# A change to a kernel

A Trainium2 kernel in Tile. Each change is traced through the code before it is run; then its result is given, and at the end why.

## The inputs

From the reference program:

~~~python
D_MODEL = 1024
BATCH = 1
SEQ = 1024
DEPTH = 2
A_HEADS = 4
A_KEY_DIM = 128
A_VAL_DIM = 128
A_KEY_WIDTH = A_HEADS * A_KEY_DIM
A_WIDTH = A_HEADS * A_VAL_DIM
HGRN_CHUNK = 64
B_WIDTH = D_MODEL - A_WIDTH
B_BLOCKS = 8
B_BLOCK_DIM = B_WIDTH // B_BLOCKS
B_CONV = 4
RG_C = 8.0
C_HEADS = 16
C_HEAD_DIM = D_MODEL // C_HEADS
Q_BLOCK = 128
D_FF = 2816
FFN_CONV = 3
EPS = 1e-6
N_EVEN = (DEPTH + 1) // 2
N_ODD = DEPTH // 2
EVEN_SIZES = (A_KEY_WIDTH, A_KEY_WIDTH, A_WIDTH, A_WIDTH, B_WIDTH, B_WIDTH)
EVEN_IN = sum(EVEN_SIZES)
ODD_SIZES = (D_MODEL, D_MODEL, D_MODEL, C_HEADS)
ODD_IN = sum(ODD_SIZES)
kernel_name = 'hybrid_hgrn2_rglru_fox_convffn'
_drawn_inputs = setup_inputs
def setup_inputs(seed: int = 0) -> dict:
    key = jax.random.key(seed)
    ks = jax.random.split(key, 20)
    f32 = jnp.float32
    nrm = jax.random.normal
    a0 = jax.random.uniform(ks[11], (N_EVEN, B_WIDTH), f32, 0.9 ** (1.0 / RG_C), 0.999 ** (1.0 / RG_C))
    return {
        'x': nrm(ks[0], (BATCH, SEQ, D_MODEL), f32),
        'norm_gains': 1.0 + 0.1 * nrm(ks[1], (DEPTH, 4, D_MODEL), f32),
        'even_w_in': nrm(ks[2], (N_EVEN, D_MODEL, EVEN_IN), f32) * D_MODEL ** -0.5,
        'hgrn_lb_logits': 0.1 * nrm(ks[3], (DEPTH + 1, A_KEY_WIDTH), f32),
        'hgrn_norm': 1.0 + 0.1 * nrm(ks[4], (N_EVEN, A_WIDTH), f32),
        'rg_conv_w': nrm(ks[5], (N_EVEN, B_CONV, B_WIDTH), f32) * B_CONV ** -0.5,
        'rg_conv_b': 0.01 * nrm(ks[6], (N_EVEN, B_WIDTH), f32),
        'rg_wa': nrm(ks[7], (N_EVEN, B_BLOCKS, B_BLOCK_DIM, B_BLOCK_DIM), f32) * B_BLOCK_DIM ** -0.5,
        'rg_ba': 0.01 * nrm(ks[8], (N_EVEN, B_WIDTH), f32),
        'rg_wx': nrm(ks[9], (N_EVEN, B_BLOCKS, B_BLOCK_DIM, B_BLOCK_DIM), f32) * B_BLOCK_DIM ** -0.5,
        'rg_bx': 0.01 * nrm(ks[10], (N_EVEN, B_WIDTH), f32),
        'rg_lambda': jnp.log(a0) - jnp.log1p(-a0),
        'even_w_out': nrm(ks[12], (N_EVEN, A_WIDTH + B_WIDTH, D_MODEL), f32) * (A_WIDTH + B_WIDTH) ** -0.5,
        'odd_w_in': nrm(ks[13], (N_ODD, D_MODEL, ODD_IN), f32) * D_MODEL ** -0.5,
        'fox_f_bias': jax.random.uniform(ks[14], (N_ODD, C_HEADS), f32, 1.0, 5.0),
        'odd_w_out': nrm(ks[15], (N_ODD, D_MODEL, D_MODEL), f32) * D_MODEL ** -0.5,
        'ffn_w_up': nrm(ks[16], (DEPTH, D_MODEL, 2 * D_FF), f32) * D_MODEL ** -0.5,
        'ffn_conv_w': nrm(ks[17], (DEPTH, FFN_CONV, 2 * D_FF), f32) * FFN_CONV ** -0.5,
        'ffn_conv_b': 0.01 * nrm(ks[18], (DEPTH, 2 * D_FF), f32),
        'ffn_w_down': nrm(ks[19], (DEPTH, D_FF, D_MODEL), f32) * D_FF ** -0.5,
    }
def setup_inputs(seed=0):
    import zlib
    import numpy as np
    out = dict(_drawn_inputs(seed))
    spreads = {}
    factors = {'hgrn_lb_logits': 8.0, 'rg_ba': 34.946, 'rg_bx': 25.755, 'ffn_conv_b': 4.76}
    for name, (base, spread) in spreads.items():
        noise = np.random.default_rng([zlib.crc32(name.encode()), seed]).standard_normal(out[name].shape)
        drawn = base * np.exp(spread * noise) if base else spread * noise
        out[name] = __import__('jax').numpy.asarray(drawn.astype(out[name].dtype))
    for name, factor in factors.items():
        out[name] = (out[name] * factor).astype(out[name].dtype)
    return out
~~~

## The kernel

This version passes the check below. Parts that the changes do not touch are left out, as marked.

~~~python
from contextlib import ExitStack
import concourse.bass as bass
import concourse.tile as tile
from concourse import mybir
from concourse.masks import make_identity
from concourse._compat import with_exitstack
F32 = mybir.dt.float32
F32R = mybir.dt.float32r
I32 = mybir.dt.int32
BF16 = mybir.dt.bfloat16
U8 = mybir.dt.uint8
AF = mybir.ActivationFunctionType
# ... lines 13 to 16 left out
P = 128
D = 1024
T = 1024
KT = D // P
HT = 512
NH = T // HT
DFF = 2816
FT = DFF // P
EPS = 1e-6
NEG = -3.0e38
# ... lines 27 to 32 stand in the diff
def hybrid_kernel(
# ... lines 34 to 58 stand in the diff
    act, dve, pe, pool = nc.scalar, nc.vector, nc.tensor, nc.gpsimd
    const = ctx.enter_context(tc.tile_pool(name="const", bufs=1))
    dram = ctx.enter_context(tc.tile_pool(name="dram", bufs=1, space=DRAM))
    hpool = ctx.enter_context(tc.tile_pool(name="hpool", bufs=4))
# ... lines 63 to 65 left out
    wp = ctx.enter_context(tc.tile_pool(name="wp", bufs=4))
    small = ctx.enter_context(tc.tile_pool(name="small", bufs=3))
    psp = ctx.enter_context(tc.tile_pool(name="psp", bufs=2, space=PSUM))
    low = [False]
    def slot(name, shape=(P, D), dt=F32):
        return spool.tile(list(shape), dt, tag="s4", name=name)
    def half_slot(name, shape=(P, HT), dt=F32):
        return mpool.tile(list(shape), dt, tag="s2", name=name)
    def bank(name):
        return psp.tile([P, HT], F32, tag="b4", name=name, bufs=4)
    def pj():
        return psp.tile([P, HT], F32, tag="pj", name="pj")
    def tr():
        return psp.tile([P, 4, P], F32, tag="tr", name="tr")
    def scoped(name, bufs, space=None):
        kw = {} if space is None else {"space": space}
        return tc.tile_pool(name=name, bufs=bufs, reuse_waits="tile", **kw)
    x_rows = [x[0, t * P : (t + 1) * P, :] for t in range(8)]
    out_rows = [out[0, t * P : (t + 1) * P, :] for t in range(8)]
    mids = [
# ... lines 86 to 88 left out
    ident = const.tile([P, P], F32, name="ident")
    make_identity(nc, ident)
    def rsqrt(v, n, tagp):
        y = small.tile([P, n], F32, tag=f"ry{n}", name=f"ry_{tagp}")
        c = small.tile([P, n], F32, tag=f"rc{n}", name=f"rc_{tagp}")
        dve.tensor_scalar(
            out=y.bitcast(I32), in0=v.bitcast(I32), scalar1=-0.5, scalar2=float(0x5F3759DF),
            op0=ALU.mult, op1=ALU.add,
        )
        for _ in range(3):
            dve.tensor_tensor(out=c, in0=y, in1=y, op=ALU.mult)
            dve.scalar_tensor_tensor(out=c, in0=c, scalar=-0.5, in1=v, op0=ALU.mult, op1=ALU.mult)
            dve.scalar_tensor_tensor(out=y, in0=c, scalar=1.5, in1=y, op0=ALU.add, op1=ALU.mult)
        return y
# ... lines 103 to 111 left out
    def load_split(src, a, alloc=None):
        b = HT // a
        raw = rawp.tile([P, a, b], F32, tag="raw", name="raw")
        nc.sync.dma_start(out=raw, in_=src)
        if alloc is None:
            hl = wp.tile([P, 2, a, b], F32R, tag="hl", name="hl")
        else:
            hl = alloc([P, 2, a, b])
        act.copy(hl[:, 0], raw)
        (pool if low[0] else dve).tensor_tensor(out=hl[:, 1], in0=raw, in1=hl[:, 0].bitcast(F32), op=ALU.subtract)
        return hl
    def split(hi, lo, src):
        act.copy(hi, src)
        dve.tensor_tensor(out=lo, in0=src, in1=hi.bitcast(F32), op=ALU.subtract)
    def mm3(o, wh, wl, xh, xl, start, stop):
# ... lines 127 to 135 stand in the diff
            w = wt[k // 4]
            mm3(o, w[:, 0, k % 4], w[:, 1, k % 4], hh[:, k, :], hl[:, k, :], k == 0, k == KT - 1)
            yield
    def proj_cols(o, wt, h, half):
        for _ in proj_steps(o, wt, h, half):
            pass
    def new_h():
        return [
            tuple(hpool.tile([P, KT, HT], F32R, tag="hT", name=f"h{s}{i}") for s in "hl")
            for i in range(NH)
        ]
    def gain_bcast(l, i):
# ... lines 148 to 154 stand in the diff
        ss = small.tile([P, n], F32, tag=f"m{n}", name="ss")
        srcs = parts if isinstance(parts, list) else [parts]
        if len(srcs) == 2:
            dve.tensor_tensor(out=ss, in0=srcs[0], in1=srcs[1], op=ALU.add)
            dve.tensor_scalar(out=ss, in0=ss, scalar1=1.0 / D, scalar2=EPS, op0=ALU.mult, op1=ALU.add)
# ... lines 160 to 173 stand in the diff
                cs = slice(q * HT, (q + 1) * HT)
                dve.scalar_tensor_tensor(
                    out=hts[i][:, cs], in0=xts[i][:, cs], scalar=rs[:, i : i + 1], in1=g[q],
                    op0=ALU.mult, op1=ALU.mult,
                )
        return hts
    def turn_rows(ts, hts, h):
        for t, ht in zip(ts, hts):
            hh, hl = h[t // 4]
            c0 = (t % 4) * P
            for q in range(2):
                tp = tr()
                for k in range(4):
                    pe.transpose(tp[:, k, :], ht[:, (4 * q + k) * P : (4 * q + k + 1) * P], ident)
                split(hh[:, 4 * q : 4 * q + 4, c0 : c0 + P], hl[:, 4 * q : 4 * q + 4, c0 : c0 + P], tp)
    def pre_norm(ts, xts, g, h):
        turn_rows(ts, norm_rows(xts, g), h)
    def tok_proj(half, tiles, wsrc, xsrc, gpost, dst, tail, early, passes=((0, 1, 2, 3),), beside=None, part=None, kept={}):
# ... lines 192 to 204 left out
        acc = {tt: bank("dn") for tt in range(4)}
# ... lines 206 to 218 left out
        def gains(tts):
            for tt in tts:
                dve.tensor_tensor(out=y1[tt][:, HT:], in0=acc[tt], in1=gpost[1], op=ALU.mult)
        for ps in passes:
            if part:
                acc = dict(enumerate([pj(), pj()] + [tr().rearrange("p a b -> p (a b)") for _ in range(2)]))
                product(1, acc, [nk - 1])
            else:
                acc = {tt: bank("dn") for tt in ps}
# ... lines 228 to 231 left out
            for n in range(0, len(ps), 2):
                tts = ps[n : n + 2]
                xts = []
# ... lines 235 to 237 left out
                rs = moments(len(tts), [ss0[:, cols], ss1[:, cols]])
                if not early:
                    gains(tts)
                for i, tt in enumerate(tts):
                    xt = slot("xt")
# ... lines 243 to 254 left out
                tail([4 * half + tt for tt in tts], xts)
    def tail_to(hn, g):
        return lambda ts, xts: pre_norm(ts, xts, g, hn)
    def ffn(l, h, xsrc, dst, tail):
        gpost = gain_bcast(l, 3)
        cw = cws[l]
        for half in range(NH):
            acts = []
            for f in range(FT):
                low[0] = f < 4
# ... lines 265 to 271 stand in the diff
                    act.activation(
                        out=y, in_=u, func=AF.Identity, scale=cw[:, 2, c : c + 1], bias=cw[:, 3, c : c + 1]
                    )
                    for d in (1, 2):
                        wcol = cw[:, 2 - d, c : c + 1]
                        dve.scalar_tensor_tensor(
                            out=y[:, d:], in0=u[:, : HT - d], scalar=wcol, in1=y[:, d:],
                            op0=ALU.mult, op1=ALU.add,
                        )
                        if half:
                            dve.scalar_tensor_tensor(
                                out=y[:, :d], in0=halo[:, c, 2 - d :], scalar=wcol, in1=y[:, :d],
                                op0=ALU.mult, op1=ALU.add,
# ... lines 285 to 287 left out
                    conv.append(y)
                gt, vl = conv
                act.activation(out=gt, in_=gt, func=AF.Gelu_apprx_tanh)
                dve.tensor_tensor(out=gt, in0=gt, in1=vl, op=ALU.mult)
# ... lines 292 to 298 stand in the diff
            room = [hpool.tile([P, 4, 2, 1, HT], F32R, tag="hT", name="wk") for _ in range(4)]
            kept = {}
            def keep(k):
                if k < 16:
                    kept[k] = load_split(wsrc(k, 1), 1, lambda shape: room[k // 4][:, k % 4])
            tok_proj(half, acts, wsrc, xsrc, gpost, dst, tail, False, passes=PASSES, beside=keep, kept=kept)
# ... lines 305 to 321 stand in the diff
    later = []
    def after(n, fn):
        later.append([n, fn])
    def run_later(force=False):
        for it in later:
            it[0] -= 1
        while later:
            due = [it for it in later if force or it[0] <= 0]
            if not due:
                break
            for it in due:
# ... lines 333 to 356 stand in the diff
        dve.tensor_tensor(out=mx, in0=mx, in1=lbv[:, 2], op=ALU.max)
        ex = small.tile([P, 3, 4], F32, tag="ex", name="ex", bufs=1)
        for i in range(3):
            dve.tensor_tensor(out=ex[:, i], in0=lbv[:, i], in1=mx, op=ALU.subtract)
        act.activation(out=ex, in_=ex, func=AF.Exp)
        dve.tensor_tensor(out=mx, in0=ex[:, 0], in1=ex[:, 1], op=ALU.add)
        dve.tensor_tensor(out=mx, in0=mx, in1=ex[:, 2], op=ALU.add)
        dve.reciprocal(out=mx, in_=mx)
        dve.tensor_tensor(out=mx, in0=ex[:, 0], in1=mx, op=ALU.mult)
        for i, (a, b) in enumerate(((0.5, 0.5), (-0.5, 0.5), (0.5, -0.5))):
            dve.tensor_scalar(out=fgc[:, i], in0=mx, scalar1=a, scalar2=b, op0=ALU.mult, op1=ALU.add)
        for dst, src in ((hg, vec[:, 12:16]), (rba, vec[:, 36:40]), (rbx, vec[:, 40:44])):
            dve.tensor_scalar(out=dst, in0=src, scalar1=0.5, scalar2=None, op0=ALU.mult)
    def decay_vectors():
        lam = vec[:, 44:48]
        e = small.tile([P, 4], F32, tag="se", name="se", bufs=1)
        a1 = small.tile([P, 4], F32, tag="sa", name="sa", bufs=1)
        a2 = small.tile([P, 4], F32, tag="sb", name="sb", bufs=1)
        dve.scalar_tensor_tensor(out=e, in0=lam, scalar=-1.0, in1=lam, op0=ALU.mult, op1=ALU.min)
        act.activation(out=e, in_=e, func=AF.Exp)
        log1p_into(sph, e, a1, a2)
        dve.tensor_scalar(out=a1, in0=lam, scalar1=-1.0, scalar2=0.0, op0=ALU.mult, op1=ALU.max)
# ... lines 379 to 409 stand in the diff
        pool.affine_select(
            out=mtmp, in_=mtmp, pattern=[[64, 2], [1, 64]], compare_op=ALU.is_ge, fill=0.0,
            base=0, channel_multiplier=-1,
        )
        pool.affine_select(
            out=mtmp, in_=mtmp, pattern=[[-64, 2], [0, 64]], compare_op=ALU.is_ge, fill=0.0,
            base=0, channel_multiplier=1,
        )
        for i in range(4):
            dve.tensor_copy(mask[:, i, :], mtmp.rearrange("p a b -> p (a b)"))
        for z in scz:
            pool.memset(z, 0.0)
    def hgrn_blocks(hd):
        tiles = {}
        c0, c1, n1 = (fgc[:, i, hd : hd + 1] for i in range(3))
        prev = [None]
        def both(nm):
            if nm not in tiles:
# ... lines 428 to 434 stand in the diff
                decays(slice(0, 2))
        def decays(hs_):
            fg, k1, kh, b = (both(nm)[:, hs_].rearrange("p h c -> p (h c)") for nm in ("fg", "k1", "kh", "b"))
            n = hs_.stop - hs_.start
            dve.tensor_scalar(out=kh, in0=fg, scalar1=n1, scalar2=c1, op0=ALU.mult, op1=ALU.add)
            dve.tensor_scalar(out=fg, in0=fg, scalar1=c1, scalar2=c0, op0=ALU.mult, op1=ALU.add)
            act.activation(out=fg, in_=fg, func=AF.Ln)
            for i in range(n):
                cs = slice(i * HT, (i + 1) * HT)
                dve.tensor_tensor_scan(b[:, cs], rst, fg[:, cs], 0.0, ALU.mult, ALU.add)
            act.activation(out=fg, in_=b, func=AF.Exp)
            act.activation(out=k1, in_=b, func=AF.Exp, scale=-1.0)
            dve.tensor_tensor(out=k1, in0=k1, in1=kh, op=ALU.mult)
            b3 = b.rearrange("p (n c) -> p n c", c=64)
            dve.tensor_tensor(out=b3, in0=b3[:, :, 63:64].to_broadcast([P, 8 * n, 64]), in1=b3, op=ALU.subtract)
            act.activation(out=b, in_=b, func=AF.Exp)
            dve.tensor_tensor(out=kh, in0=kh, in1=b, op=ALU.mult)
            def turn(half):
                kT = tr()
                for i in range(4):
# ... lines 455 to 478 stand in the diff
            st = tr()
            for i in range(4):
                cs = slice(i * P, (i + 1) * P)
                pe.matmul(st[:, i, :], k1[:, cs], q[:, cs], start=True, stop=True)
            sc = scz[half]
            dve.copy_predicated(sc, mask, st)
            ups = [bank("u").rearrange("p (a b) -> p a b", b=P) for _ in range(2)]
            for n in range(8):
                r0 = 64 * (n % 2)
                pe.matmul(
                    ups[n % 2][:, n // 2, :], kt[r0 : r0 + 64, n // 2, :], v[r0 : r0 + 64, n // 2, :],
                    start=True, stop=True,
                )
            states = []
            for n in range(8):
                states.append(prev[0])
                if n % 4 == 0:
                    sg4 = half_slot("S", (P, 4, P))
                s = sg4[:, n % 4, :]
                u = ups[n % 2][:, n // 2, :]
                if prev[0] is None:
                    dve.tensor_copy(s, u)
                else:
                    dve.scalar_tensor_tensor(
                        out=s, in0=prev[0], scalar=fg[:, 64 * n + 63 : 64 * n + 64], in1=u,
                        op0=ALU.mult, op1=ALU.add,
                    )
                prev[0] = s
            after(8, lambda: combine(half, states))
        def combine(half, states):
            q, sg, sc = both("q")[:, half], both("sg")[:, half], scz[half]
            v = both("v")[:, half].rearrange("p (a b) -> p a b", b=P)
            om = bank("om").rearrange("p (a b) -> p a b", b=P)
            for i in range(4):
                pe.matmul(om[:, i, :], sc[:, i, :], v[:, i, :], start=True, stop=False, skip_group_check=True)
                for e2 in range(2):
# ... lines 515 to 517 left out
                    c0 = i * P + 64 * e2
# ... lines 519 to 524 left out
            ss = small.tile([P, 4], F32, tag="ss4", name="ss4")
            dve.tensor_reduce(out=ss, in_=on, axis=AX.X, op=ALU.add)
            dve.tensor_scalar(out=ss, in0=ss, scalar1=1.0 / P, scalar2=EPS, op0=ALU.mult, op1=ALU.add)
            rs = rsqrt(ss, 4, "hg")
            dve.tensor_tensor(out=on, in0=om, in1=rs.unsqueeze(2).to_broadcast([P, 4, P]), op=ALU.mult)
            def finish():
                oT = tr()
                for i in range(4):
                    pe.transpose(oT[:, i, :], on[:, i, :], ident)
                dve.scalar_tensor_tensor(
                    out=sg, in0=sg, scalar=1.0, in1=oT.rearrange("p a b -> p (a b)"), op0=ALU.add, op1=ALU.mult
                )
                m = mix[hd][half] = slot("mix", (P, 2, HT), F32R)
                g_c = hg[:, hd : hd + 1]
                act.mul(m[:, 0], sg, g_c)
                dve.scalar_tensor_tensor(
# ... lines 541 to 556 stand in the diff
                dve.scalar_tensor_tensor(
                    out=xf[:, d:], in0=o[:, : HT - d], scalar=wcol, in1=xf[:, d:], op0=ALU.mult, op1=ALU.add
                )
                if half:
                    dve.scalar_tensor_tensor(
                        out=xf[:, :d], in0=rh[:, c, 3 - d :], scalar=wcol, in1=xf[:, :d],
                        op0=ALU.mult, op1=ALU.add,
                    )
            if not half:
# ... lines 566 to 572 stand in the diff
            if not half:
                return
            ra, ix, a, w = (t.rearrange("p h c -> p (h c)") for t in (gas, gxs, xfs, ws))
            dve.scalar_tensor_tensor(out=ix, in0=ix, scalar=1.0, in1=a, op0=ALU.add, op1=ALU.mult)
            act.activation(out=a, in_=ra, func=AF.Exp, scale=spn[:, cc], bias=spn[:, cc])
            act.activation(out=ra, in_=ra, func=AF.Tanh, scale=sph[:, cc], bias=sph[:, cc])
            dve.tensor_tensor(out=w, in0=a, in1=a, op=ALU.mult)
            dve.scalar_tensor_tensor(out=w, in0=w, scalar=1.0, in1=ra, op0=ALU.add, op1=ALU.mult)
            act.activation(out=w, in_=w, func=AF.Sqrt)
# ... lines 582 to 637 stand in the diff
    tail = tail_to(h2, gain_bcast(0, 2))
# ... lines 639 to 649 stand in the diff
    zd = dram.tile([16, T], F32, tag="zd", name="zd")
    gs = {}
    def gate_setup():
# ... lines 653 to 666 stand in the diff
            base=0, channel_multiplier=-1,
        )
        pool.affine_select(
# ... lines 670 to 672 left out
        onr = gs["crs"][:, 4, :]
        pool.tensor_copy(onr, ones)
# ... lines 675 to 677 left out
    def gate_logits(half):
        wf = gs["wf"]
        o = pj()
        hh, hl = h3[half]
        for k in range(KT):
            pe.matmul(o, wf[:, k, :], hh[:, k, :], start=(k == 0), stop=False)
            pe.matmul(o, wf[:, k, :], hl[:, k, :], start=False, stop=(k == KT - 1))
        zt = half_slot("zt", (16, HT))
        act.copy(zt, o[32:48, :])
# ... lines 687 to 693 stand in the diff
        log1p_into(ls, e, s1, s2)
        dve.tensor_scalar(out=z, in0=z, scalar1=0.0, scalar2=None, op0=ALU.min)
        dve.scalar_tensor_tensor(out=ls, in0=ls, scalar=-2.0, in1=z, op0=ALU.mult, op1=ALU.add)
        dve.tensor_tensor_scan(s1, ones, ls, 0.0, ALU.mult, ALU.add)
    def gate_rows():
        s1, pfx, c, crs = gs["seg"][2], gs["seg"][6], gs["seg"][7], gs["crs"]
        off = pj()
        pe.matmul(off[:, 0:2], pfx, s1[:, P - 2 : P], start=True, stop=True)
        offs = small.tile([P, 1], F32, tag="offs", name="offs", bufs=1)
# ... lines 703 to 719 left out
        if (par, nm) not in bufs:
# ... lines 721 to 737 left out
    def evac_k(j, half, o):
        cs = slice(half * HT, (half + 1) * HT)
        k1, k2 = proj[j]["k"]
# ... lines 741 to 747 left out
    def evac_v(j, half, o):
        vT = half_slot("vT")
        act.copy(vT, o)
        vs = proj[j]["v"]
        def finish():
            t = tr() if j == 7 else pj().rearrange("p (a b) -> p a b", b=P)
            for i in range(4):
                pe.transpose(t[:, i, :], vT[:, i * P : (i + 1) * P], ident)
            kb = slice(4 * half, 4 * half + 4)
            for i in range(2):
                mine, oth = MINE[i], MINE[1 - i]
                split(vs[i][:, kb, mine], vs[i][:, kb, oth], t[:, :, mine])
            if half:
# ... lines 761 to 767 stand in the diff
        def fetch(nm):
# ... lines 769 to 775 stand in the diff
                fetch(nm)
        for nm, half in order:
            if nm not in ws:
                fetch(nm)
            o = bank("pr") if j == 0 and nm == "q" else pj()
            for _ in proj_steps(o, ws[nm], h3, half):
                run_later()
                yield
            EVAC[nm](j, half, o)
            if nm == "k" and half:
# ... lines 786 to 789 left out
        for nm, src in (("q", qa), ("k", ka)):
# ... lines 791 to 795 left out
    def attention():
        groups = [(j, i, g4) for j in range(8) for i, g4 in (GORD if j < 7 else GLAST)]
        units, pieces = [], []
        for gi, (j, i, g4) in enumerate(groups):
            first = len(units)
# ... lines 801 to 812 left out
        outs = {}
        pend = []
        def score(gi, b, c0):
            j, i, g4 = groups[gi]
            q1, q2 = (proj[j]["q"][n][i] for n in range(2))
            k1, k2 = (proj[j]["k"][n][i] for n in range(2))
            nk = (b + 1) * P
            qs = slice(b * P, nk)
            st = prs[gi].setdefault(b, {"lgs": []})
            if c0 == 0:
                st["nm"] = small.tile([P, 2], F32, tag="nm", name="nm", bufs=6)
                st["sm"] = small.tile([P, 2], F32, tag="sm", name="sm", bufs=6)
                st["p"] = slot("pl") if b >= 4 else half_slot("ps")
            nm, sm, p = st["nm"], st["sm"], st["p"]
# ... lines 827 to 866 left out
        def weigh_unit(gi, u, pt, n):
# ... lines 868 to 886 left out
            if last:
# ... lines 888 to 890 left out
                c0 = 256 * (g4 % 2)
                nc.sync.dma_start(out=od[j][g4 // 2][mine, c0 : c0 + 256], in_=ot[mine, :])
        at = 0
        for n in range(len(units) + 1):
            while at < len(pieces) and pieces[at][0] <= n:
                _, gi, b, c0 = pieces[at]
# ... lines 897 to 899 left out
            if n < len(units):
                yield groups[units[n][0]][0], "t", n
                pend.append(turn_unit(*units[n]))
            if len(pend) == 2 or n == len(units):
                yield groups[pend[0][0]][0], "w", n
                weigh_unit(*pend.pop(0))
    ms = [[None] * 8 for _ in range(NH)]
    part = []
    EARLY = 2
    def load_mix(half, j):
        m = ms[half][j] = slot("m1", (P, 2, HT), F32R)
        oj = rawp.tile([P, HT], F32, tag="raw", name="oj")
# ... lines 912 to 919 stand in the diff
        def fetch():
# ... lines 921 to 927 stand in the diff
            if k == 0:
                acc = [pj() for _ in range(2)]
            if len(ready) < len(turns):
                fetch()
            w, m = ready[n], ms[0][k]
            for i in range(2):
                ah, al = (m[:, e, (t0 + i) * P : (t0 + i + 1) * P] for e in range(2))
                mm3(acc[i], ah, al, w[:, 0, 0], w[:, 1, 0], k == 0, k == 6)
                yield
# ... lines 937 to 944 left out
        for _ in early_out():
# ... lines 946 to 950 left out
        for _ in range(n):
# ... lines 952 to 955 left out
    first = project(0, [(nm, half) for half in range(NH) for nm in "qkv"])
# ... lines 957 to 959 left out
    def tail_attention(ts, xts):
        hts = norm_rows(xts, g3)
# ... lines 962 to 974 left out
    for _ in first:
# ... lines 976 to 1001 left out
    low[0] = False
    h4 = new_h()
    gpost = gain_bcast(1, 1)
    tail = tail_to(h4, gain_bcast(1, 2))
# ... lines 1006 to 1022 stand in the diff
    import concourse.tile as _tile
    from concourse import mybir as _mybir
# ... lines 1025 to 1032 stand in the diff
        dt = _mybir.dt.from_np(_np.dtype(dtype))
        args.append(nc.dram_tensor(f"out_{i}_dram", shape, dt, kind="ExternalOutput").ap())
    with _tile.TileContext(nc) as tc:
        hybrid_kernel(tc, *args)
# ... lines 1037 to 1039 left out
~~~

## The check

Each version is built for the chip and then run in the instruction-level simulator with its race detector on. The run must end, and the outputs must be finite and agree with the reference within bounds. A version can fail by a data race, a semaphore race, a deadlock, NaN or inf, wrong values, a read of memory that it has not written, or a refusal by the build. The simulator fills memory that was never written with NaN and refuses most reads of bytes that still belong to an earlier tile. Tile gives a tile its slot at its first write; tiles of one tag take their slots in the order in which the code first writes them, while other ready work may be reordered; a deadlock over slots is found when the kernel is built. The race detector takes semaphore waits and drains, with what follows from them, as order. Queue order serves between TensorE's matmuls and transposes, except in the row-tile case below; on another engine it does not order a compute instruction's write after an earlier compute instruction's read, whatever the distance. It also counts as data races, when nothing orders them, two engines on one PSUM bank and 32-partition quadrant, reads included; two matmuls from different row tiles of one tiling mode into one bank and quadrant; and two Pool instructions in which different Q7 cores both read or both write the same 16 partitions, the cores being counted from each operand's start partition. A wait on an engine's compute instruction covers its earlier compute instructions. Most reads of SBUF or PSUM bytes last written under another tensor's name are refused, padding included.

## Change 1, to the kernel above

~~~diff
--- before.py
+++ after.py
@@ -27,6 +27,9 @@
 NSLOT = 23
 NHALF = 11
 KDEL, SDEL, GDEL, YDEL = 26, 8, 14, 20
+SPREAD, VDEL, VDEL0, KDEL0, SDEL0, SSQ = 3, 4, 16, 26, (34, 14), 5
+DVEADD = (), (1, 2, 3, 4, 5, 6, 7)
+R1K = 4
 ALT = ("query",)
 PASSES = ((0, 1), (2,), (3,))
 @with_exitstack
@@ -34,25 +37,21 @@
     ctx: ExitStack,
     tc: tile.TileContext,
     x: bass.AP,
-    norm_gains: bass.AP,
-    even_w_in: bass.AP,
-    hgrn_lb_logits: bass.AP,
-    hgrn_norm: bass.AP,
-    rg_conv_w: bass.AP,
-    rg_conv_b: bass.AP,
-    rg_wa: bass.AP,
-    rg_ba: bass.AP,
-    rg_wx: bass.AP,
-    rg_bx: bass.AP,
-    rg_lambda: bass.AP,
-    even_w_out: bass.AP,
-    odd_w_in: bass.AP,
-    fox_f_bias: bass.AP,
-    odd_w_out: bass.AP,
-    ffn_w_up: bass.AP,
-    ffn_conv_w: bass.AP,
-    ffn_conv_b: bass.AP,
-    ffn_w_down: bass.AP,
+    x_cols: bass.AP,
+    gains: bass.AP,
+    gain_cols: bass.AP,
+    vecs: bass.AP,
+    conv: bass.AP,
+    fox_bias: bass.AP,
+    w_first: bass.AP,
+    w_mix: bass.AP,
+    w_gates: bass.AP,
+    w_out0: bass.AP,
+    w_qkv: bass.AP,
+    w_forget: bass.AP,
+    w_out1: bass.AP,
+    w_up: bass.AP,
+    w_down: bass.AP,
     out: bass.AP,
 ):
     nc = tc.nc
@@ -127,9 +126,8 @@
         pe.matmul(o, wh, xh, start=start, stop=False)
         pe.matmul(o, wh, xl, start=False, stop=False)
         pe.matmul(o, wl, xh, start=False, stop=stop)
-    def load_cols(w, c0, alloc=None):
-        wr = w[:, c0 : c0 + P].rearrange("(k p) c -> p k c", p=P)
-        return [load_split(wr[:, 4 * i : 4 * i + 4, :], 4, alloc) for i in range(2)]
+    def load_cols(w, alloc=None):
+        return [load_split(w[i].rearrange("p (k c) -> p k c", k=4), 4, alloc) for i in range(2)]
     def proj_steps(o, wt, h, half):
         hh, hl = h[half]
         for k in range(KT):
@@ -148,7 +146,7 @@
         gs = []
         for n in range(2):
             g = half_slot(f"gain{l}{i}")
-            nc.gpsimd.dma_start(out=g, in_=norm_gains[l, i, n * HT : (n + 1) * HT].partition_broadcast(P))
+            nc.gpsimd.dma_start(out=g, in_=gains[l, i, n * HT : (n + 1) * HT].partition_broadcast(P))
             gs.append(g)
         return gs
     def moments(n, parts):
@@ -160,14 +158,14 @@
         else:
             dve.tensor_scalar(out=ss, in0=srcs[0], scalar1=1.0 / D, scalar2=EPS, op0=ALU.mult, op1=ALU.add)
         return rsqrt(ss, n, "m")
-    def norm_rows(xts, g, inplace=False):
+    def norm_rows(xts, g):
         n = len(xts)
         ss = small.tile([P, n], F32, tag=f"ss{n}", name="ss")
         hts = []
         for i in range(n):
-            ht = half_slot("sq", (P, D), BF16) if inplace else slot("ht")
+            ht = slot("ht")
             act.activation(out=ht, in_=xts[i], func=AF.Square, accum_out=ss[:, i : i + 1])
-            hts.append(xts[i] if inplace else ht)
+            hts.append(ht)
         rs = moments(n, ss)
         for i in range(n):
             for q in range(2):
@@ -265,7 +263,7 @@
                 conv = []
                 for s in range(2):
                     c = s * FT + f
-                    wt = load_cols(ffn_w_up[l], c * P)
+                    wt = load_cols(w_up[l, c])
                     u = pj()
                     proj_cols(u, wt, h, half)
                     y = half_slot("cv")
@@ -292,7 +290,7 @@
                 a = slot("act", (P, 2, HT), F32R)
                 split(a[:, 0], a[:, 1], gt)
                 acts.append(a)
-            wsrc = lambda k, nh: ffn_w_down[l, k * P : (k + 1) * P, nh * HT : (nh + 1) * HT].unsqueeze(1)
+            wsrc = lambda k, nh: w_down[l, k * P : (k + 1) * P, nh * HT : (nh + 1) * HT].unsqueeze(1)
             if l == 0 or half == 0:
                 tok_proj(half, acts, wsrc, xsrc, gpost, dst, tail, True)
                 continue
@@ -305,17 +303,17 @@
     fgc = const.tile([P, 3, 4], F32, name="fgc")
     hvec = const.tile([P, 16], F32, name="hvec")
     vec = const.tile([P, 48], F32, name="vec")
+    gcol = const.tile([P, KT], F32, name="gcol")
     sph = const.tile([P, 4], F32, name="sph")
     spn = const.tile([P, 4], F32, name="spn")
     cws = [const.tile([P, 4, 2 * FT], F32, name=f"cw{l}") for l in range(2)]
+    ones = const.tile([P, P], F32, name="ones")
     fb = const.tile([16, 1], F32, name="fb")
     halo = const.tile([P, 2 * FT, 2], F32, name="halo")
     rh = const.tile([P, 4, 3], F32, name="rh")
     mask = const.tile([P, 4, P], U8, name="mask")
-    rst = const.tile([P, HT], BF16, name="rst")
     cmask = const.tile([P, P], U8, name="cmask")
     negs = const.tile([P, P], F32, name="negs")
-    bdw = [const.tile([P, P], F32, name=f"bd{n}") for n in range(2)]
     hg, rba, rbx = (hvec[:, 4 * i : 4 * i + 4] for i in range(3))
     cvw = vec[:, 16:32].rearrange("p (r h) -> p r h", r=4)
     cvb = vec[:, 32:36]
@@ -333,24 +331,6 @@
                 later.remove(it)
                 it[1]()
     def mixer_vectors():
-        vt = half_slot("vt", (P, P))
-        pool.memset(vt, 0.0)
-        srcs = [
-            (hgrn_lb_logits.rearrange("r (h p) -> (r h) p", p=P), 12),
-            (hgrn_norm.rearrange("r (h p) -> (r h) p", p=P), 4),
-            (rg_conv_w[0].rearrange("r (h p) -> (r h) p", p=P), 16),
-            (rg_conv_b.rearrange("r (h p) -> (r h) p", p=P), 4),
-            (rg_ba.rearrange("r (h p) -> (r h) p", p=P), 4),
-            (rg_bx.rearrange("r (h p) -> (r h) p", p=P), 4),
-            (rg_lambda.rearrange("r (h p) -> (r h) p", p=P), 4),
-        ]
-        r = 0
-        for s, n in srcs:
-            nc.sync.dma_start(out=vt[r : r + n, :], in_=s)
-            r += n
-        tv = tr()[:, 0, :]
-        pe.transpose(tv, vt, ident)
-        dve.tensor_copy(vec, tv[:, :48])
         lbv = vec[:, 0:12].rearrange("p (r h) -> p r h", r=3)
         mx = small.tile([P, 4], F32, tag="mx", name="mx", bufs=1)
         dve.tensor_tensor(out=mx, in0=lbv[:, 0], in1=lbv[:, 1], op=ALU.max)
@@ -379,31 +359,9 @@
         dve.scalar_tensor_tensor(out=sph, in0=sph, scalar=2.0, in1=a1, op0=ALU.mult, op1=ALU.add)
         dve.tensor_scalar(out=sph, in0=sph, scalar1=4.0, scalar2=None, op0=ALU.mult)
         dve.tensor_scalar(out=spn, in0=sph, scalar1=-1.0, scalar2=None, op0=ALU.mult)
-    def conv_vectors():
-        for l in range(2):
-            for j in range(2):
-                ct = half_slot("ct", (P, P))
-                pool.memset(ct, 0.0)
-                for i in range(2):
-                    tap = 2 * j + i
-                    s = ffn_conv_w[l, tap] if tap < 3 else ffn_conv_b[l]
-                    nc.gpsimd.dma_start(
-                        out=ct[i * 2 * FT : (i + 1) * 2 * FT, :], in_=s.rearrange("(f p) -> f p", p=P)
-                    )
-                def turn(l=l, j=j, ct=ct):
-                    tv = tr()[:, 0, :]
-                    pe.transpose(tv, ct, ident)
-                    dve.tensor_copy(
-                        cws[l][:, 2 * j : 2 * j + 2, :], tv[:, : 4 * FT].rearrange("p (i f) -> p i f", i=2)
-                    )
-                after(16 + 4 * l + 2 * j, turn)
-        nc.gpsimd.dma_start(out=fb, in_=fox_f_bias.rearrange("o c -> c o"))
-    w_in = even_w_in[0]
     mix = [[None] * NH for _ in range(8)]
     h = new_h()
     scz = [half_slot("scz", (P, 4, P)) for _ in range(NH)]
-    for w in bdw:
-        pool.memset(w, 0.0)
     def masks():
         mtmp = half_slot("mtmp", (P, 2, 64))
         pool.memset(mtmp, 1.0)
@@ -428,7 +386,9 @@
                 tiles[nm] = slot(nm, (P, NH, HT))
             return tiles[nm]
         def forget(half, o):
-            act.activation(out=both("fg")[:, half], in_=o, func=AF.Tanh, scale=0.5)
+            fg = both("fg")[:, half]
+            scaled(fg, o, half)
+            act.activation(out=fg, in_=fg, func=AF.Tanh, scale=0.5)
             if hd == 0:
                 decays(slice(half, half + 1))
             elif half:
@@ -455,24 +415,27 @@
                     pe.transpose(kT[:, i, :], both("kh")[:, half, i * P : (i + 1) * P], ident)
                 act.copy(both("kt")[:, half], kT.rearrange("p a b -> p (a b)"))
             for i in range(n):
-                after(KDEL + 2 * i, lambda half=hs_.start + i: turn(half))
+                after((KDEL if hd or hs_.start else KDEL0) + 2 * i, lambda half=hs_.start + i: turn(half))
         def query(half, o):
-            q = both("q")[:, half]
-            act.activation(out=q, in_=o, func=AF.Tanh, scale=0.5)
-            dve.scalar_tensor_tensor(out=q, in0=q, scalar=1.0, in1=o, op0=ALU.add, op1=ALU.mult)
+            q, y = both("q")[:, half], half_slot("s")
+            scaled(y, o, half)
+            act.activation(out=q, in_=y, func=AF.Tanh, scale=0.5)
+            dve.scalar_tensor_tensor(out=q, in0=q, scalar=1.0, in1=y, op0=ALU.add, op1=ALU.mult)
             dve.scalar_tensor_tensor(out=q, in0=q, scalar=0.5, in1=both("fg")[:, half], op0=ALU.mult, op1=ALU.mult)
         def value(half, o):
             vT = half_slot("s")
-            act.copy(vT, o)
+            scaled(vT, o, half)
             def turn():
                 t = tr()
                 for i in range(4):
                     pe.transpose(t[:, i, :], vT[:, i * P : (i + 1) * P], ident)
                 act.copy(both("v")[:, half], t.rearrange("p a b -> p (a b)"))
-            after(4, turn)
+            after(VDEL if hd or half else VDEL0, turn)
         def gate(half, o):
-            act.activation(out=both("sg")[:, half], in_=o, func=AF.Tanh, scale=0.5)
-            after(SDEL, lambda: scores(half))
+            sg = both("sg")[:, half]
+            scaled(sg, o, half)
+            act.activation(out=sg, in_=sg, func=AF.Tanh, scale=0.5)
+            after(SDEL if hd else SDEL0[half], lambda: scores(half))
         def scores(half):
             fg, k1, q, kt, v = (both(nm)[:, half] for nm in ("fg", "k1", "q", "kt", "v"))
             kt, v = (t.rearrange("p (a b) -> p a b", b=P) for t in (kt, v))
@@ -541,16 +504,17 @@
                     out=m[:, 1], in0=sg, scalar=g_c, in1=m[:, 0].bitcast(F32), op0=ALU.mult, op1=ALU.subtract
                 )
             after(10, finish)
-        return [(512, forget), (0, query), (1024, value), (1536, gate)]
+        return [(4 + hd, forget), (hd, query), (8 + hd, value), (12 + hd, gate)]
     hs = {}
     def rg_x(c):
         cc = slice(c, c + 1)
-        for w, src in zip(bdw, (rg_wa, rg_wx)):
-            for i in range(2):
-                nc.gpsimd.dma_start(out=w[64 * i : 64 * i + 64, 64 * i : 64 * i + 64], in_=src[0, 2 * c + i])
+        bdw = const.tile([P, 2, P], F32, tag="bdw", name="bdw")
+        nc.gpsimd.dma_start(out=bdw, in_=w_gates[c].rearrange("p (a b) -> p a b", a=2))
         xfs, gas, gxs, ws = (slot(n, (P, NH, HT)) for n in ("xf", "ga", "gx", "w"))
         def conv(half, o):
-            xf = xfs[:, half]
+            xf, y = xfs[:, half], half_slot("s")
+            scaled(y, o, half)
+            o = y
             act.activation(out=xf, in_=o, func=AF.Identity, scale=cvw[:, 3, cc], bias=cvb[:, cc])
             for d in (1, 2, 3):
                 wcol = cvw[:, 3 - d, cc]
@@ -566,7 +530,7 @@
                 dve.tensor_copy(rh[:, c, :], o[:, HT - 3 :])
             after(GDEL, lambda: gates(half))
         def gates(half):
-            for gts, w, bias in ((gas, bdw[0], rba), (gxs, bdw[1], rbx)):
+            for gts, w, bias in ((gas, bdw[:, 0], rba), (gxs, bdw[:, 1], rbx)):
                 gp = bank("gp")
                 pe.matmul(gp, w, xfs[:, half], start=True, stop=True)
                 act.activation(out=gts[:, half], in_=gp, func=AF.Tanh, scale=0.5, bias=bias[:, cc])
@@ -582,56 +546,114 @@
             dve.scalar_tensor_tensor(out=w, in0=w, scalar=0.5, in1=ix, op0=ALU.mult, op1=ALU.mult)
             dve.tensor_tensor_scan(ix, a, w, 0.0, ALU.mult, ALU.add)
             hs[c] = gxs
-        return [(2048, conv)]
+        return [(16 + c, conv)]
     def rg_y(c):
         def gelu(half, o):
             gy = half_slot("s")
-            act.activation(out=gy, in_=o, func=AF.Gelu_apprx_tanh)
+            scaled(gy, o, half)
+            act.activation(out=gy, in_=gy, func=AF.Gelu_apprx_tanh)
             def finish():
                 dve.tensor_tensor(out=gy, in0=gy, in1=hs[c][:, half], op=ALU.mult)
                 m = mix[4 + c][half] = slot("mix", (P, 2, HT), F32R)
                 split(m[:, 0], m[:, 1], gy)
             after(YDEL, finish)
-        return [(2560, gelu)]
+        return [(20 + c, gelu)]
     def block(evac, halves, wt, new=pj):
         for half in halves:
             o = new()
             for _ in proj_steps(o, wt, h, half):
                 run_later()
             evac(half, o)
-    g = gain_bcast(0, 0)
+    rb = slot("rb", (P, NH, HT))
+    def scaled(y, o, half):
+        dve.tensor_tensor(out=y, in0=o, in1=rb[:, half], op=ALU.mult)
+    def load_x(half, k, acc):
+        xr = half_slot("xr")
+        nc.sync.dma_start(out=xr, in_=x_cols[k * P : (k + 1) * P, half * HT : (half + 1) * HT])
+        hh, hl = h[half]
+        g = gcol[:, k : k + 1]
+        act.mul(hh[:, k, :], xr, g)
+        dve.scalar_tensor_tensor(
+            out=hl[:, k, :], in0=xr, scalar=g, in1=hh[:, k, :].bitcast(F32), op0=ALU.mult, op1=ALU.subtract
+        )
+        if k == 0:
+            act.activation(out=acc, in_=xr, func=AF.Square)
+            return
+        act.activation(out=xr, in_=xr, func=AF.Square)
+        (dve if k in DVEADD[half] else pool).tensor_tensor(out=acc, in0=acc, in1=xr, op=ALU.add)
+    def root_squares(half, acc):
+        st = tr()
+        for t in range(4):
+            pe.matmul(st[:, t, 0:2], acc[:, t * P : (t + 1) * P], ones[:, 0:2], start=True, stop=True)
+        ss = small.tile([P, 4], F32, tag="rx", name="rx")
+        dve.tensor_scalar(out=ss, in0=st[:, :, 0], scalar1=1.0 / D, scalar2=EPS, op0=ALU.mult, op1=ALU.add)
+        rs = rsqrt(ss, 4, "x")
+        for t in range(4):
+            dve.tensor_scalar(
+                out=acc[:, t * P : (t + 1) * P], in0=ident, scalar1=rs[:, t : t + 1], scalar2=None, op0=ALU.mult
+            )
+        def spread():
+            o = tr().rearrange("p a b -> p (a b)")
+            pe.matmul(o, ones, acc, start=True, stop=True)
+            act.copy(rb[:, half], o)
+        return spread
+    nc.scalar.dma_start(out=gcol, in_=gain_cols)
+    pool.memset(ones, 1.0)
+    rst = half_slot("rst", (P, HT), BF16)
     pool.memset(rst, 1.0)
     pool.memset(rst.rearrange("p (n c) -> p n c", c=64)[:, :, 0:1], 0.0)
-    xts = []
-    for t in range(8):
-        xt = slot("xt")
-        nc.sync.dma_start(out=xt, in_=x_rows[t])
-        xts.append(xt)
     order = [(hgrn_blocks, 1), (hgrn_blocks, 2), (hgrn_blocks, 3)]
     order += [(fn, c) for c in range(4) for fn in (rg_x, rg_y)]
-    with tc.manual_schedule(engines={nc.tensor.engine}):
-        ts = lambda n: range(2 * n, 2 * n + 2)
-        rows = lambda n: norm_rows(xts[2 * n : 2 * n + 2], g, True)
-        for n in ((0,), (1,), (2, 3)):
-            turn_rows(n, norm_rows(xts[n[0] : n[-1] + 1], g, True), h)
-        rest = [rows(n) for n in (2, 3)]
-        mixer_vectors()
+    with tc.manual_schedule(engines={nc.tensor.engine, nc.sync.engine}):
+        accs = [half_slot("acc") for _ in range(NH)]
+        ws = []
+        for k in range(KT):
+            ws.append(load_split(w_first[k].rearrange("p (b c) -> p b c", b=4), 4, lambda s: slot("w0", s, F32R)))
+            load_x(0, k, accs[0])
+        nc.sync.dma_start(out=vec, in_=vecs)
         blocks = hgrn_blocks(0)
-        low[0] = True
-        ws = [load_cols(w_in, col, None if n < 2 else lambda s: slot("w0", s, F32R)) for n, (col, _) in enumerate(blocks)]
-        low[0] = False
-        masks()
-        for half in range(NH):
-            for n, (col, evac) in enumerate(blocks):
-                block(evac, [half], ws[n], (lambda: bank("py")) if evac.__name__ in ALT else pj)
-                if half == 0 and n in (2, 3):
-                    turn_rows(ts(n), rest[n - 2], h)
+        def first(n, half, o):
+            hh, hl = h[half]
+            for k in range(KT):
+                w = ws[k]
+                mm3(o, w[:, 0, n], w[:, 1, n], hh[:, k, :], hl[:, k, :], k == 0, k == KT - 1)
+                yield
+        outs = [bank("py") for _ in blocks]
+        steps = [first(n, 0, o) for n, o in enumerate(outs)]
+        for k in range(KT):
+            for st in steps:
+                next(st)
+            if k == SSQ:
+                spread = root_squares(0, accs[0])
+                for k2 in range(KT):
+                    load_x(1, k2, accs[1])
+        for n, (_, evac1) in enumerate(blocks):
+            o = bank("py") if n and evac1.__name__ in ALT else pj()
+            for k, _ in enumerate(first(n, 1, o)):
+                run_later()
+                if n == 0 and k == SPREAD:
+                    spread()
+                if n == 0 and k == R1K:
+                    spread = root_squares(1, accs[1])
+                    mixer_vectors()
+                    masks()
+                    for (_, evac), o0 in zip(blocks, outs):
+                        evac(0, o0)
+            if n == 1:
+                spread()
+                evac2(1, o2)
+            if n == 0:
+                evac2, o2 = evac1, o
+            else:
+                evac1(1, o)
         for fn, i in order:
             if fn is hgrn_blocks and i == 1:
-                conv_vectors()
+                for l in range(2):
+                    nc.gpsimd.dma_start(out=cws[l], in_=conv[l].rearrange("p (j f) -> p j f", j=4))
+                nc.gpsimd.dma_start(out=fb, in_=fox_bias)
                 decay_vectors()
             for col, evac in fn(i):
-                block(evac, range(NH), load_cols(w_in, col + i * P), (lambda: bank("py")) if fn is rg_y or evac.__name__ in ALT else pj)
+                block(evac, range(NH), load_cols(w_mix[col]), (lambda: bank("py")) if fn is rg_y or evac.__name__ in ALT else pj)
         run_later(True)
     h2 = new_h()
     gpost = gain_bcast(0, 1)
@@ -639,11 +661,10 @@
     for half in range(NH):
         tok_proj(
             half, [mix[k][half] for k in range(8)],
-            lambda k, nh: even_w_out[0, k * P : (k + 1) * P, nh * HT : (nh + 1) * HT].unsqueeze(1),
+            lambda k, nh: w_out0[k * P : (k + 1) * P, nh * HT : (nh + 1) * HT].unsqueeze(1),
             x_rows, gpost, mids[0], tail, half == 0,
         )
     h3 = new_h()
-    w_in1 = odd_w_in[0]
     od = [[dram.tile([P, HT], F32, tag=f"od{j}_{i}", name=f"od{j}_{i}") for i in range(NH)] for j in range(8)]
     qa = dram.tile([16, 4, T], F32, tag="qa", name="qa")
     ka = dram.tile([16, 4, T], F32, tag="ka", name="ka")
@@ -653,14 +674,13 @@
         segs = slot("segs", (P, 8, P))
         gs["seg"] = [segs[:, i, :] for i in range(8)]
         gs["crs"] = slot("crs", (P, 5, P), F32R)
-        ones, pfx = gs["seg"][5], gs["seg"][6]
+        pfx = gs["seg"][6]
         prefix = pfx.rearrange("p (a b) -> p a b", b=8)
         wf = gs["wf"] = slot("wf", (P, KT, P), F32R)
         wr = rawp.tile([P, KT, 16], F32, tag="raw", name="wfr")
-        nc.sync.dma_start(out=wr, in_=w_in1[:, 3072:3088].rearrange("(k p) c -> p k c", p=P))
+        nc.sync.dma_start(out=wr, in_=w_forget.rearrange("p (k c) -> p k c", k=KT))
         pool.memset(wf.bitcast(F32), 0.0)
         split(wf[:, :, 0:16], wf[:, :, 32:48], wr)
-        pool.memset(ones, 1.0)
         pool.memset(prefix, 1.0)
         pool.affine_select(
             out=prefix, in_=prefix, pattern=[[8, 16], [1, 8]], compare_op=ALU.is_gt, fill=0.0,
@@ -687,7 +707,7 @@
         dve.scalar_tensor_tensor(out=zt, in0=o[0:16, :], scalar=fb, in1=zt, op0=ALU.add, op1=ALU.add)
         nc.sync.dma_start(out=zd[:, half * HT : (half + 1) * HT], in_=zt)
     def gate_sums():
-        z, e, s1, s2, ls, ones = gs["seg"][:6]
+        z, e, s1, s2, ls = gs["seg"][:5]
         nc.sync.dma_start(out=z, in_=zd.rearrange("h (s c) -> (h s) c", c=P))
         dve.scalar_tensor_tensor(out=e, in0=z, scalar=-1.0, in1=z, op0=ALU.mult, op1=ALU.min)
         act.activation(out=e, in_=e, func=AF.Exp)
@@ -761,7 +781,7 @@
                 proj[j]["ready"] = True
         after(4, finish)
     EVAC = {"q": evac_q, "k": evac_k, "v": evac_v}
-    COL = {"q": 0, "k": D, "v": 2 * D}
+    COL = {"q": 0, "k": 8, "v": 16}
     def project(j, order):
         pr = proj[j] = {"ready": False, "scores": False}
         ws = {}
@@ -769,7 +789,7 @@
             alloc = None
             if j == 0 and nm == "v":
                 alloc = lambda shape: slot("w0", shape, F32R)
-            ws[nm] = load_cols(w_in1, COL[nm] + j * P, alloc)
+            ws[nm] = load_cols(w_qkv[COL[nm] + j], alloc)
             pr[nm] = qkv_slots(j % 2, nm)
         if j == 0:
             for nm in "qkv":
@@ -912,8 +932,8 @@
         nc.sync.dma_start(out=oj, in_=od[j][half])
         act.copy(m[:, 0], oj)
         pool.tensor_tensor(out=m[:, 1], in0=oj, in1=m[:, 0].bitcast(F32), op=ALU.subtract)
-    def w_out1(k, nh):
-        return odd_w_out[0, k * P : (k + 1) * P, nh * HT : (nh + 1) * HT].unsqueeze(1)
+    def out1(k, nh):
+        return w_out1[k * P : (k + 1) * P, nh * HT : (nh + 1) * HT].unsqueeze(1)
     def early_out():
         turns = [(t0, k) for t0 in (0, 2) for k in range(7)]
         ready = []
@@ -921,7 +941,7 @@
             t0, k = turns[len(ready)]
             if t0 == 0:
                 load_mix(0, k)
-            ready.append(load_split(w_out1(k, 1), 1))
+            ready.append(load_split(out1(k, 1), 1))
         for _ in range(EARLY):
             fetch()
         for n, (t0, k) in enumerate(turns):
@@ -1006,17 +1026,54 @@
     load_mix(0, 7)
     for half in range(NH):
         tok_proj(
-            half, ms[half], w_out1, mids[1], gpost, mids[2], tail, half == 0,
+            half, ms[half], out1, mids[1], gpost, mids[2], tail, half == 0,
             beside=(lambda k: load_mix(1, k)) if half == 0 else None,
             part=part if half == 0 else None,
         )
     ffn(1, h4, mids[2], out_rows, lambda ts, xts: None)
 _INS = [
-    "x", "norm_gains", "even_w_in", "hgrn_lb_logits", "hgrn_norm", "rg_conv_w", "rg_conv_b", "rg_wa", "rg_ba",
-    "rg_wx", "rg_bx", "rg_lambda", "even_w_out", "odd_w_in", "fox_f_bias", "odd_w_out", "ffn_w_up",
-    "ffn_conv_w", "ffn_conv_b", "ffn_w_down",
+    "x", "x_cols", "gains", "gain_cols", "vecs", "conv", "fox_bias", "w_first", "w_mix", "w_gates", "w_out0", "w_qkv",
+    "w_forget", "w_out1", "w_up", "w_down",
 ]
 _OUTS = [((1, 1024, 1024), "float32")]
+def _layout(inputs):
+    import numpy as np
+    a = {k: np.asarray(v) for k, v in inputs.items()}
+    x = a["x"]
+    w0, w1, up = a["even_w_in"][0], a["odd_w_in"][0], a["ffn_w_up"]
+    def blocks(w):
+        lead, n = w.shape[:-2], w.shape[-1]
+        w = w.reshape(*lead, 2, 4, P, n // P, P)
+        d = len(lead)
+        return w.transpose(*range(d), d + 3, d, d + 2, d + 1, d + 4).reshape(*lead, n // P, 2, P, 4 * P)
+    rows = [
+        a["hgrn_lb_logits"], a["hgrn_norm"], a["rg_conv_w"][0], a["rg_conv_b"], a["rg_ba"], a["rg_bx"],
+        a["rg_lambda"],
+    ]
+    gates = np.zeros((4, P, 2, P), x.dtype)
+    for n, w in enumerate((a["rg_wa"][0], a["rg_wx"][0])):
+        for i in range(8):
+            r = slice(64 * (i % 2), 64 * (i % 2) + 64)
+            gates[i // 2, r, n, r] = w[i]
+    conv = np.concatenate([a["ffn_conv_w"], a["ffn_conv_b"][:, None]], 1)
+    return {
+        "x": x,
+        "x_cols": x[0].T,
+        "gains": a["norm_gains"],
+        "gain_cols": a["norm_gains"][0, 0].reshape(KT, P).T,
+        "vecs": np.concatenate([r.reshape(-1, P) for r in rows]).T,
+        "conv": conv.reshape(2, 4, 2 * FT, P).transpose(0, 3, 1, 2).reshape(2, P, 8 * FT),
+        "fox_bias": a["fox_f_bias"].T,
+        "w_first": w0.reshape(KT, P, 6, 4, P)[:, :, :4, 0][:, :, [1, 0, 2, 3]].reshape(KT, P, 4 * P),
+        "w_mix": blocks(w0),
+        "w_gates": gates.reshape(4, P, 2 * P),
+        "w_out0": a["even_w_out"][0],
+        "w_qkv": blocks(w1[:, : 3 * D]),
+        "w_forget": w1[:, 3 * D :].reshape(KT, P, 16).transpose(1, 0, 2).reshape(P, KT * 16),
+        "w_out1": a["odd_w_out"][0],
+        "w_up": blocks(up),
+        "w_down": a["ffn_w_down"],
+    }
 def kernel(**inputs):
     import numpy as _np
     import concourse.bacc as _bacc
@@ -1025,8 +1082,9 @@
     from concourse.bass_utils import run_bass_kernel_spmd as _run
     nc = _bacc.Bacc("TRN2", target_bir_lowering=False, num_devices=1)
     arrays, args = {}, []
+    laid = _layout(inputs)
     for name in _INS:
-        a = _np.ascontiguousarray(inputs[name])
+        a = _np.ascontiguousarray(laid[name])
         arrays[f"in_{name}_dram"] = a
         args.append(nc.dram_tensor(f"in_{name}_dram", a.shape, _mybir.dt.from_np(a.dtype), kind="ExternalInput").ap())
     for i, (shape, dtype) in enumerate(_OUTS):
~~~

### Trace

1. The hunks in order.
- Constants: the delays SPREAD, VDEL, VDEL0, KDEL0, SDEL0, SSQ, plus DVEADD and R1K.
- Parameters: 16 laid-out inputs replace the raw ones.
- `load_cols` takes a block; `gain_bcast` reads `gains`; `norm_rows` loses `inplace`.
- const pool: adds `gcol` and `ones`, drops `rst` and the two `bdw`.
- `mixer_vectors` loses its DMAs and transpose; `conv_vectors` goes.
- Head functions: `scaled` multiplies PSUM by `rb`; new delays.
- `rg_x`: a `bdw` tile of const tag "bdw" and a `y` of tag s2. `rg_y`: scaled.
- Start: `rb` (s4), `load_x`, `root_squares`, `rst` in s2, sync added to the manual schedule, 8 w0 tiles, four b4 banks.
- Layer 1: `ones` comes from const; `out1` is a renamed helper; `_layout` is new.

2. Arguments. `_INS` lists x, x_cols, gains, gain_cols, vecs, conv, fox_bias, w_first, w_mix, w_gates, w_out0, w_qkv, w_forget, w_out1, w_up, w_down, which is the signature's order. Does a local name shadow one? `conv` is rebound only inside `rg_x` and `ffn`, and `gains` only inside `tok_proj`, so `conv[l]` in the main body is the parameter. `first` is reassigned by `project(...)` only after its generators are spent. No printed line still calls `w_out1` as a function; left-out lines cannot be judged.

3. Layouts. `blocks(w0)`: reshape (2,4,128,24,128), transpose (3,0,2,1,4), giving [n,i,p,k,c]. `w[i]` as "p (k c)" is row (4i+k)·128+p, the old order. For `up`, d=1 and the axes are (0,4,1,3,2,5), giving (2,44,2,128,512), so `w_up[l, c]` fits. The old column 512+128·hd is block 4+hd, 2048 is 16+c, 2560 is 20+c, D is 8. `w_first` keeps head 0 of the first four groups, reordered [1,0,2,3]: forget, query, value, gate, matching `blocks`. `vecs` has 12+4+16+4+4+4+4 = 48 rows, transposed to [128,48]. `conv` ends (2,128,176) = 4·44 columns, tap-major. `gates[i // 2, r, n, r]` is the old block diagonal, with its zeros supplied by the host. All agree.

4. The algebra. Previously h = x·rs·g; now `hh + hl` = x·g, with rs applied after the product. rs is per token, the free axis of every projection output, so the scaling commutes. `root_squares`: `matmul(st[:, t, 0:2], acc[:, t·128..], ones[:, 0:2])` gives per-token sums on the output partitions. `acc` block t then becomes ident·rs[:, t], and ones.T @ acc puts rs[token] on all partitions. The convolution needs the scaled input: `o = y` precedes the taps and the `rh` copy, so the halo is scaled too. No projection is left unscaled: forget, query, value, gate, conv and gelu each call `scaled`.

5. In-place square: `act.activation(out=xr, in_=xr, func=AF.Square)` after `act.mul(hh, xr, g)` and a DVE read of xr. Is the write ordered after ACT's own earlier read? The DVE op reads hh, so it waits for `act.mul`, and Square must wait for the DVE read of xr. That chain orders it. `acc` at k=0 is a plain write, so later adds read initialised bytes. Half 0 adds on Pool, half 1 (k 1..7) on DVE; all operands are in SBUF from partition 0, so each Q7 core stays on its own partitions.

6. PSUM at the start. `outs` takes all four b4 banks, one group per bank, so `start=True` in one cannot clear another's bits; the Trainium skill's PSUM page limits that clearing to the bank and quadrants written. In `st` the four starts share a bank, but each is one complete matmul, and clearing touches bits, not data. Could PE stall for ever? Order: k 0..5 of four groups, `root_squares(0)` (needs acc0, from eight loads already issued), k 6,7, then forget half 1 in pj, with `spread` at k=3 in tr. At k=4 come `root_squares(1)` and `evac(0, o0)`, whose rb half 0 was written by the earlier spread. The next b4 bank is query half 1 at n=1, after those evacuations. No PE instruction waits on a later one.

7. Half 1: at n=1's end `spread()` is half 1's (rebound at n=0,k=4), then `evac2(1, o2)` is forget, then query. Query reads fg after forget wrote it. pj holds forget's bank until then; n=2 takes the second pj and n=3 reuses the first. rb[:, 1] is written before every read.

8. Delays for head 0, counted from k=4 of n=0: n=0 leaves 3 steps, n=1 ends at 11, n=2 at 19, n=3 at 27. Value turn 0 at 16. kT turn 0 at 26, scores(0) at 34. Forget 1 registers at 11, so its kT turn is at 37. Value 1 registers at 19, turn at 23. Gate 1 registers at 27, scores(1) at 41. combine(0) at 42, combine(1) at 49. Each kt and v half is filled before its scores, and half 0's states precede half 1's.

9. s2 slots, NHALF 11 by name (the pool line is left out). Loading: rst, acc0, acc1 and at most 8 rotating xr. The xr are released by ops written earlier, so a full pool only waits. Mixing: rst 1, scz 2, S up to 4, two `on` results if they use this tag (the line is left out), one y or vT: about 10. The old head-1 region also held ct tiles, now gone. In the RG phase scz and rst are dead, and gy pairs plus y are few.

10. s4 slots, 23 by name. Start: 8 w0 + rb + 8 head-0 tiles = 17. After gate half 1 the w0 go. RG at c=3: mix 12, plus two, gx of c=2, four new tiles, rb: 20. Both fit.

11. sync in manual order: w and x loads, vec, x half 1, then weights of head 1. Each waits only on releases by instructions written earlier, so no cycle closes. The one-buffer `bdw`: gates(1) of c runs 14 steps after conv half 1, inside the 16 steps of `rg_y(c)`, before `rg_x(c+1)` writes its tile. The DMA waits for that release and all of `bdw` is written.

12. Layer 1: `ones` is const and memset at the start; `onr` and the scan read it. seg[5] is now unwritten, and no printed line reads it. Const space drops 2048 bytes and gains 32+512+1024.

13. Operand rules: `scaled` has one PSUM input and one in SBUF; `st[:, :, 0]` is an fp32 PSUM read; `act.mul` with a column scale and F32R output already occurs in `finish`. Nothing new is illegal.

14. Weighing: no fault was found in the printed lines. The riskiest new access is the read of `rb[:, half]` by `scaled`, closed by `act.copy(rb[:, half], o)` in `spread()`, placed before each half's evacuation. The remaining risk is slot pressure in s2, whose bound partly sits in left-out lines. The forecast is a pass.

Verdict before the run: it passes the check (chance of passing: 80 in 100).

### Result

The version passed the check.

## Why change 1 passed

A near version read memory that it had not written, or went out of bounds:

~~~text
RuntimeError: Attempt to read data for sbuf tensor kt_502 (id: 79) accessed memory that's uninitialized
~~~

From that version to this one (the hunks that bear on the fault; 3 others are left out):

~~~diff
--- before.py
+++ after.py
@@ -28,5 +28,7 @@
 NHALF = 11
 KDEL, SDEL, GDEL, YDEL = 26, 8, 14, 20
-SPREAD = 3
+SPREAD, VDEL, VDEL0, KDEL0, SDEL0, SSQ = 3, 4, 16, 26, (34, 14), 5
+DVEADD = (), (1, 2, 3, 4, 5, 6, 7)
+R1K = 4
 ALT = ("query",)
 PASSES = ((0, 1), (2,), (3,))
@@ -414,5 +416,5 @@
                 act.copy(both("kt")[:, half], kT.rearrange("p a b -> p (a b)"))
             for i in range(n):
-                after(KDEL + 2 * i, lambda half=hs_.start + i: turn(half))
+                after((KDEL if hd or hs_.start else KDEL0) + 2 * i, lambda half=hs_.start + i: turn(half))
         def query(half, o):
             q, y = both("q")[:, half], half_slot("s")
@@ -429,10 +431,10 @@
                     pe.transpose(t[:, i, :], vT[:, i * P : (i + 1) * P], ident)
                 act.copy(both("v")[:, half], t.rearrange("p a b -> p (a b)"))
-            after(4, turn)
+            after(VDEL if hd or half else VDEL0, turn)
         def gate(half, o):
             sg = both("sg")[:, half]
             scaled(sg, o, half)
             act.activation(out=sg, in_=sg, func=AF.Tanh, scale=0.5)
-            after(SDEL, lambda: scores(half))
+            after(SDEL if hd else SDEL0[half], lambda: scores(half))
         def scores(half):
             fg, k1, q, kt, v = (both(nm)[:, half] for nm in ("fg", "k1", "q", "kt", "v"))
@@ -632,10 +634,10 @@
                 if n == 0 and k == SPREAD:
                     spread()
+                if n == 0 and k == R1K:
+                    spread = root_squares(1, accs[1])
                     mixer_vectors()
                     masks()
                     for (_, evac), o0 in zip(blocks, outs):
                         evac(0, o0)
-                if n == 1 and k == SPREAD:
-                    spread = root_squares(1, accs[1])
             if n == 1:
                 spread()
~~~

The weak place is the countdown between `turn`, which fills `kt`, and `scores`, which reads it as a matmul operand. Only the `after` delays make `turn` come first in the code; if `scores` is written first, there is no earlier write for Tile to order it behind.

In the old order, head 0's gate came 24 steps after forget in the same half, so 24 + 8 beat 26. The new start evacuates all four half-0 outputs at one point, `evac(0, o0)`.

The near version kept `KDEL` 26 and `SDEL` 8 there: `scores(0)` ran at step 8, `turn` at 26. That matches the message, an uninitialized read of `kt_502`; likely this is head 0, half 0, as the message names no instruction. Its half 1 was also wrong by count (not run): with four steps left after the evacuation, forget registers at 12 and turns at 38, while gate registers at 28 and scores at 36.

This version uses `KDEL0` 26 and `SDEL0` (34, 14): 26 before 34. Half 1 turns at 11 + 26 = 37 and scores at 27 + 14 = 41. The value turns, at 16 and 23, also come first. The deciding rule, that never-written memory reads as uninitialized, comes from the message; the order comes from the code.

On a chip. No chip run of this version is shown, and a pass in the simulator leaves that open.

The trace in hindsight. Step 8 decided it: its recount (26, 34, 37, 41, 42, 49) holds, and it closes the `kt` order that the near version broke. Step 14 nevertheless named the read of `rb` as riskiest, where the near run points to `kt`.

Step 9 is false in "In the RG phase scz and rst are dead": head 3's last `scores` runs 8 steps after its gate and `combine` 8 later, so `scz` is still read at the last of the 16 steps of the first `rg_x`. Step 2's "only inside `rg_x` and `ffn`" misses `_layout`, which binds its own `conv`, harmlessly.

Steps 2 and 9 rested partly on left-out lines; the pass settles the build doubts there, including slot pressure in s2.

To carry over. When a change moves several evacuations to one point in a countdown scheduler like `after`, recount for each head and half the step that fills a tile against the step that reads it, since a fixed delay may have relied on the old spacing.
